# A change to a kernel

A Trainium2 kernel in Tile. Each change is traced through the code before it is run; then its result is given, and at the end why.

## The inputs

From the reference program:

~~~python
D_MODEL = 1024
BATCH = 1
SEQ = 512
DEPTH = 1
PLE_DIM = 256
RMS_EPS = 1e-6
ROPE_THETA = 10000.0
RET_HEADS = 8
RET_DK = D_MODEL // RET_HEADS
RET_DV = 2 * RET_DK
RET_CHUNK = 128
RET_QK_W = RET_HEADS * RET_DK
RET_V_W = RET_HEADS * RET_DV
NSA_HEADS = 16
NSA_GROUPS = 2
NSA_HPG = NSA_HEADS // NSA_GROUPS
NSA_DH = 64
NSA_Q_W = NSA_HEADS * NSA_DH
NSA_KV_W = NSA_GROUPS * NSA_DH
NSA_GATE_W = 3 * NSA_HEADS
CMP_LEN = 32
CMP_STRIDE = 16
CMP_HIDDEN = 256
SEL_BLOCK = 64
SEL_TOPN = 8
WINDOW = 512
NSA_QBLOCK = 64
FORCE_SCORE = 1e6
NEG_INF = -1e30
MLP_HIDDEN = 4 * D_MODEL
IN_SPLITS = [RET_QK_W, RET_QK_W, RET_V_W, RET_V_W, NSA_Q_W] + [NSA_KV_W] * 6 + [NSA_GATE_W]
D_IN = sum(IN_SPLITS)
kernel_name = "hybrid_retention_nsa_gated_block"
_drawn_inputs = setup_inputs
def setup_inputs(seed: int = 0) -> dict:
    key = jax.random.key(seed)
    ks = jax.random.split(key, 24)
    nrm = lambda k, shape, fan_in: jax.random.normal(k, shape, jnp.float32) * (fan_in ** -0.5)
    gain = lambda k, shape: 1.0 + 0.02 * jax.random.normal(k, shape, jnp.float32)
    L = DEPTH
    offs = jax.random.randint(ks[2], (BATCH, 1), 0, 1024, dtype=jnp.int32)
    return {
        "x": jax.random.normal(ks[0], (BATCH, SEQ, D_MODEL), jnp.float32),
        "p": jax.random.normal(ks[1], (DEPTH, BATCH, SEQ, PLE_DIM), jnp.float32),
        "positions": offs + jnp.arange(SEQ, dtype=jnp.int32)[None, :],
        "norm_mix_g": gain(ks[3], (L, D_MODEL)),
        "w_in": nrm(ks[4], (L, D_MODEL, D_IN), D_MODEL),
        "ret_gn_g": gain(ks[5], (L, RET_V_W)),
        "w_ret_o": nrm(ks[6], (L, RET_V_W, D_MODEL), RET_V_W),
        "cmp_pe_k": 0.1 * jax.random.normal(ks[7], (L, CMP_LEN, NSA_DH), jnp.float32),
        "cmp_k_w1": nrm(ks[8], (L, CMP_LEN * NSA_DH, CMP_HIDDEN), CMP_LEN * NSA_DH),
        "cmp_k_w2": nrm(ks[9], (L, CMP_HIDDEN, NSA_DH), CMP_HIDDEN),
        "cmp_pe_v": 0.1 * jax.random.normal(ks[10], (L, CMP_LEN, NSA_DH), jnp.float32),
        "cmp_v_w1": nrm(ks[11], (L, CMP_LEN * NSA_DH, CMP_HIDDEN), CMP_LEN * NSA_DH),
        "cmp_v_w2": nrm(ks[12], (L, CMP_HIDDEN, NSA_DH), CMP_HIDDEN),
        "w_nsa_o": nrm(ks[13], (L, NSA_Q_W, D_MODEL), NSA_Q_W),
        "w_merge_gate": nrm(ks[14], (L, D_MODEL, 2 * D_MODEL), D_MODEL),
        "w_out": nrm(ks[15], (L, D_MODEL, D_MODEL), D_MODEL),
        "norm_mlp_g": gain(ks[16], (L, D_MODEL)),
        "w_mlp_up": nrm(ks[17], (L, D_MODEL, MLP_HIDDEN), D_MODEL),
        "w_mlp_down": nrm(ks[18], (L, MLP_HIDDEN, D_MODEL), MLP_HIDDEN),
        "norm_ple_g": gain(ks[19], (L, D_MODEL)),
        "w_ple_gate": nrm(ks[20], (L, D_MODEL, D_MODEL), D_MODEL),
        "w_ple_proj": nrm(ks[21], (L, PLE_DIM, D_MODEL), PLE_DIM),
        "norm_final_g": gain(ks[22], (D_MODEL,)),
    }
def setup_inputs(seed=0):
    import zlib
    import numpy as np
    out = dict(_drawn_inputs(seed))
    spreads = {}
    factors = {'norm_mix_g': 4.362,
     'ret_gn_g': 8.0,
     'cmp_pe_k': 22.559,
     'cmp_pe_v': 30.16,
     'norm_mlp_g': 12.611,
     'norm_ple_g': 200.0,
     'norm_final_g': 22.487,
     'w_ple_gate': 21.688,
     'p': 8.0,
     'w_ple_proj': 8.0}
    for name, (base, spread) in spreads.items():
        noise = np.random.default_rng([zlib.crc32(name.encode()), seed]).standard_normal(out[name].shape)
        drawn = base * np.exp(spread * noise) if base else spread * noise
        out[name] = __import__('jax').numpy.asarray(drawn.astype(out[name].dtype))
    for name, factor in factors.items():
        out[name] = (out[name] * factor).astype(out[name].dtype)
    return out
~~~

## The kernel

This version passes the check below. Parts that the changes do not touch are left out, as marked.

~~~python
from contextlib import ExitStack
import numpy as np
import concourse.bass as bass
import concourse.tile as tile
from concourse import mybir
F32 = mybir.dt.float32
F32R = mybir.dt.float32r
I32 = mybir.dt.int32
AF = mybir.ActivationFunctionType
ALU = mybir.AluOpType
AX = mybir.AxisListType
PSUM = bass.MemoryType.PSUM
P = 128
S = 512
D = 1024
KT = D // P
NH = 8
NQ = 4
EPS = 1e-6
NEG = -1e30
GELU_C = 0.7978845608028654
MAGIC = 1.5 * 2.0**23
MAGIC_HI = 1.5 * 2.0**33
TWO_PI_1 = 6.28125
TWO_PI_2 = 0.00193500518798828125
TWO_PI_3 = 6.283185307179586 - TWO_PI_1 - TWO_PI_2
HALF_SHUFFLE = [(j + 16) % 32 for j in range(32)]
C_ID, C_CADD, C_C01 = 0, 128, 256
C_INVR, C_SGNR, C_INVN, C_SGNN = 288, 289, 291, 292
C_COLS = 294
G_MIX, G_MLP, G_PLE, G_GN = 0, 8, 16, 24
class Piece:
    def __init__(self, src, n=1024, width=512, keep=None):
        self.src, self.n, self.width = src, n, width
        self.keep = keep
        self.raw, self.hi, self.lo = None, {}, {}
    def parts(self, c0=0, c1=None):
        return [(self, i) for i in range(c0 // self.width, -(-(c1 or self.n) // self.width))] if self.width else [(self, 0)]
    def cols(self, c0, c1):
        i = c0 // self.width
        c = slice(c0 - i * self.width, c1 - i * self.width)
        return self.hi[i][:, c], self.lo[i][:, c]
class Item:
# ... lines 44 to 50 stand in the diff
    a, b = list(a), list(b)
    while a or b:
        if not b or (a and ca / ta <= cb / tb):
            ca += a[0].cost
            out.append(a.pop(0))
        else:
            cb += b[0].cost
            out.append(b.pop(0))
    return out
class Op:
    def __init__(self, eng, cost, fn, deps=(), prio=0.0, take=(), give=()):
        self.eng, self.cost, self.fn, self.deps, self.prio = eng, cost, fn, [d for d in deps if d], prio
        self.take, self.give = tuple(take), tuple(give)
        self.end = None
def arrange(ops, rings):
    lag = {"pe": 0.2, "act": 0.15, "dve": 0.15, "pool": 0.15, "dma": 0.0}
    free = dict.fromkeys(lag, 0.0)
    ring = {tag: [] for tag in rings}
    slot, out = {}, []
    ops = list(ops)
    while ops:
        best = None
        for i, op in enumerate(ops):
            t, ok = free[op.eng], True
            for d in op.deps:
                if d.end is None:
                    ok = False
                    break
                t = max(t, d.end + (lag[d.eng] if d.eng != op.eng else 0.06))
            if not ok:
                continue
            for tag in op.take:
                k = len(ring[tag]) - rings[tag]
                if k >= 0:
                    if ring[tag][k] is None:
                        ok = False
                        break
                    t = max(t, ring[tag][k])
            if ok and (best is None or (t, op.prio) < best[:2]):
                best = t, op.prio, i
        t, _, i = best
        op = ops.pop(i)
        op.end = free[op.eng] = t + op.cost
        for tag in op.take:
            slot[tag, op] = len(ring[tag])
            ring[tag].append(None)
        for tag, taker in op.give:
            ring[tag][slot[tag, taker]] = op.end + lag[op.eng]
        out.append(op)
    return out
def layer_kernel(tc: tile.TileContext, a: dict, out: bass.AP):
    with ExitStack() as ctx:
        _layer_kernel(ctx, tc, a, out)
def _layer_kernel(ctx, tc, a, out):
    nc = tc.nc
    pe, act, dve, pool, sp = nc.tensor, nc.scalar, nc.vector, nc.gpsimd, nc.sync
    ctx.enter_context(tc.manual_schedule())
    open_pools = {}
    P_ = {}
    def open_(name, **kw):
        g = tc.tile_pool(name=name, reuse_waits="tile", **kw)
        P_[name] = g.__enter__()
        open_pools[name] = g
        return P_[name]
    def close(*names):
        for n in names:
            open_pools.pop(n).__exit__(None, None, None)
    const = open_("const", bufs=1)
    wp = open_("wp", bufs=2)
    sm = open_("sm", bufs=2)
    dram = open_("dram", bufs=1, space=bass.MemoryType.DRAM)
    psp = open_("psp", bufs=1, space=PSUM)
    def bank(tag, shape=(P, S)):
        return psp.tile(list(shape), F32, tag=tag, name="ps_" + tag, bufs={"s": 2, "t": 2}.get(tag, 1))
    psp.tile([P, 2 * S], F32, tag="s", name="ps_s", bufs=2)
    order, pieces_ = [], []
# ... lines 127 to 133 stand in the diff
            sp.dma_start(p.raw, p.src)
    def split(n, low=True, eng=dve):
# ... lines 136 to 142 stand in the diff
        if not p.width:
            return
        c = slice(i * p.width, min((i + 1) * p.width, p.n))
        if i not in p.hi:
            p.hi[i] = part_tile(p, i, c, "hi")
            act.activation(p.hi[i], p.raw[:, c], AF.Copy)
# ... lines 149 to 155 stand in the diff
        while issued[0] < len(pieces_) and (issued[0] < 3 or pieces_[issued[0] - 3] in done):
            issue(pieces_[issued[0]])
    def defer(fn):
        deferred.append(fn)
    def run(items):
        for it in items:
            order.extend(it.parts)
        for p, _ in order:
            if p not in pieces_:
                pieces_.append(p)
        n = 0
        for it in items:
            for _ in it.parts:
                if not it.apart:
                    split(n)
                n += 1
            if it.pe:
                it.pe()
            for p, _ in it.parts:
# ... lines 175 to 182 stand in the diff
                for fn in [deferred.pop(0) for _ in range(len(deferred))]:
                    fn()
            if it.post:
                it.post()
    def mm3(ps, sh, sl, mh, ml, first, last):
        pe.matmul(ps, sh, mh, start=first, stop=False)
        pe.matmul(ps, sh, ml, start=False, stop=False)
        pe.matmul(ps, sl, mh, start=False, stop=last)
    def dense(tag, pieces, xs, post, nsub=2, off=0):
        st = {}
        get, nk = xs
        mats = [(pieces[(k + off) // 8], (k + off) % 8 * P, k) for k in range(nk)]
        its, seen = [], set()
        for part in np.array_split(np.arange(nk), nsub):
            mine = [mats[i] for i in part]
            new = []
            for p, c, _ in mine:
                for q in p.parts(c, c + P):
                    if q not in seen:
                        seen.add(q)
                        new.append(q)
            def go(mine=mine):
                if "ps" not in st:
                    st["ps"] = bank(tag)
                x = get()
                for p, c, k in mine:
                    mm3(st["ps"], *p.cols(c, c + P), *x[k], k == 0, k == nk - 1)
            fin = (lambda: post(st["ps"])) if part[-1] == nk - 1 else None
            its.append(Item(0.65 * len(mine), go, fin, new))
        return its
    def rsqrt(v, n, tag, eng=dve):
        yi = sm.tile([P, n], I32, tag=tag + "y", name="rs_y")
        q = sm.tile([P, n], F32, tag=tag + "q", name="rs_q")
        r = sm.tile([P, n], F32, tag=tag + "r", name="rs_r")
        y = yi.bitcast(F32)
        dve.tensor_scalar(yi, v.bitcast(I32), -0.5, float(0x5F3759DF), op0=ALU.mult, op1=ALU.add)
        def then(o, x, c, op, z):
            if eng is pool:
                eng.tensor_single_scalar(x, x, c, op=op)
                eng.tensor_tensor(o, x, z, op=ALU.mult)
            else:
                eng.scalar_tensor_tensor(o, x, c, z, op0=op, op1=ALU.mult)
        eng.tensor_tensor(q, y, y, op=ALU.mult)
        eng.tensor_tensor(q, q, v, op=ALU.mult)
        eng.tensor_scalar(r, q, 0.375, -1.25, op0=ALU.mult, op1=ALU.add)
        eng.tensor_tensor(r, r, q, op=ALU.mult)
        then(y, r, 1.875, ALU.add, y)
        eng.tensor_tensor(q, y, y, op=ALU.mult)
        then(q, q, -0.5, ALU.mult, v)
        then(y, q, 1.5, ALU.add, y)
        return y
    def parts(pool_, t, tag, name, late=False, **kw):
        hi = pool_.tile(list(t.shape), F32R, tag=tag + "h", name=name + "h", **kw)
        lo = pool_.tile(list(t.shape), F32R, tag=tag + "l", name=name + "l", **kw)
        act.activation(hi, t, AF.Copy)
        low = lambda: dve.tensor_tensor(lo, t, hi.bitcast(F32), op=ALU.subtract)
        if late:
            defer(low)
        else:
            low()
        return hi, lo
    T = {"blk": {}}
    cst = const.tile([P, C_COLS], F32, name="cst")
    gains = const.tile([P, 40], F32, name="gains")
    ident = cst[:, C_ID : C_ID + P]
    ident_r = const.tile([P, P], F32R, name="ident_r")
    mask_r = const.tile([P, 256], F32R, name="mask_r")
    ones = const.tile([P, 2], F32, name="ones")
    half_pi = const.tile([P, 1], F32, name="half_pi")
    gate = const.tile([P, NQ, 48], F32, name="gate")
    pp_dram = dram.tile([P, NQ, D], F32, name="pp_dram")
    def token_rstd(accs, tag):
        def sums():
            ps = bank("t")
# ... lines 257 to 260 left out
        def after():
            v = sm.tile([P, NQ], F32, tag=tag + "v", name="v")
            dve.tensor_scalar(v, T["ss"][:, 0 : 2 * NQ].rearrange("p (t o) -> p t o", o=2)[:, :, 0], 1.0 / D, EPS, op0=ALU.mult, op1=ALU.add)
            T[tag] = rsqrt(v, NQ, tag)
        return Item(0.3, sums, after)
    def over_partitions(tag, dst):
        def go():
            T["bc"] = bank("t")
            for t in range(NQ):
                pe.matmul(T["bc"][:, t * P : (t + 1) * P], T[tag][:, t : t + 1].broadcast_to([P, P]), ident, start=True, stop=True)
        return Item(0.9, go, lambda: act.activation(dst(), T["bc"], AF.Copy))
    items = []
    add = items.append
    def table(pool_, name, ci, cs, tmp):
# ... lines 275 to 289 left out
        def ends():
            ang, kk, _, _ = T[name]
# ... lines 292 to 300 left out
    def load_positions(t):
        for i in range(2):
            sp.dma_start(t[64 * i : 64 * i + 64], a["positions"][:, i * (S // 2) : (i + 1) * (S // 2)].broadcast_to([64, S // 2]))
# ... lines 304 to 308 left out
    w_pp = [Piece(a["w_ple_proj"][i]) for i in range(2)]
    NV = 304
    w_nv = [Piece(a["w_nvg"][:, 3 * c : min(3 * c + 3, KT), :].rearrange("p k n -> p (k n)"), NV * min(3, KT - 3 * c), NV) for c in range(3)]
    def start():
# ... lines 313 to 329 left out
        for k in range(2):
            sp.dma_start(pT[:, k, :], a["pT"][:, k, :])
            if k == 0:
                issue(w_pp[0])
        for k in range(0, KT, 2):
            sp.dma_start(xT[:, k : k + 2, :], a["xT"][:, k : k + 2, :])
        issue(w_pp[1])
        sp.dma_start(cst, a["consts"])
        sp.dma_start(gains, a["gains"])
# ... lines 339 to 342 left out
        T["p"] = [parts(ap, pT[:, k, :], f"p{k}", "p") for k in range(2)]
# ... lines 344 to 359 left out
    for nh in range(2):
        for t in range(NQ):
            def go(nh=nh, t=t):
                w = w_pp[nh]
                T["pp"] = bank(("d", "v")[t % 2])
# ... lines 365 to 367 left out
            def post(nh=nh, t=t):
                sb = P_["a0"].tile([P, S], F32, tag="pps", name="pp_sb", bufs=8)
                if nh == 0 and t % 2:
# ... lines 371 to 373 left out
                sp.dma_start(pp_dram[:, t, nh * S : (nh + 1) * S], sb)
                if nh == 0 and t < 3:
                    square_x(2 * t)
                    square_x(2 * t + 1)
            early = {(0, 0): w_pp[0].parts(), (0, 2): w_pp[1].parts(), (1, 1): [(w_nv[0], 0), (w_nv[0], 1)]}
            add(Item(1.3, go, post, early.get((nh, t), ()), 0))
            if (nh, t) == (1, 0):
# ... lines 381 to 413 left out
    for k in range(KT):
        add(Item(0, None, lambda k=k: make_h(k + 2) if k + 2 <= KT else None))
        def go(k=k):
            if k == 0:
                T["nv"] = [bank(x, (P, NV)) for x in ("d", "v", "s", "s")]
# ... lines 419 to 422 left out
        add(Item(1.5, go, post_nv if k == KT - 1 else None, w_nv[k // 3].parts(k % 3 * NV, (k % 3 + 1) * NV) if k > 1 else (), 2))
    def cmp_start():
# ... lines 425 to 428 left out
        sp.dma_start(T["pes"], a["cmp_pe"])
        sp.dma_start(T["w2"], a["cmp_w2"])
        T["mask"] = n1.tile([P, 256], F32, tag="gl1", name="mask")
        sp.dma_start(T["mask"], a["mask"])
# ... lines 433 to 458 left out
    def post_key(br):
        def post(ps):
            t1 = rope_nsa(ps, 0.125)
            for g in range(2):
                r_ = slice(64 * g, 64 * g + 64)
                o_ = slice(64 * (1 - g), 64 * (1 - g) + 64)
                src = t1[r_].rearrange("p (b j) -> p b j", b=NQ)
                d1 = T["kc1"][g][:, 32:].rearrange("p (b r j) -> p b r j", b=NQ, r=2)[:, :, br, :]
                d2 = T["kc2"][g][:, 32:].rearrange("p (b r j) -> p b r j", b=NQ, r=2)[:, :, br, :]
                act.activation(d1[r_], src, AF.Copy)
                act.activation(d1[o_], src, AF.Copy)
                pool.tensor_tensor(d2[r_], src, d1[r_].bitcast(F32), op=ALU.subtract)
                pool.tensor_tensor(d2[o_], src, d1[r_].bitcast(F32), op=ALU.subtract)
        return post
    vc = dense("t", [Piece(a["w_nsa"][1])], hs, post_vc)
    items += [vc[0], table_n[1], vc[1], Item(0, lambda: close("nw", "a0"))]
    items += dense("t", [Piece(a["w_nsa"][0])], hs, post_kc)
    items += dense("d", [Piece(a["w_nsa"][2])], hs, post_key(0))
    items += dense("v", [Piece(a["w_nsa"][3])], hs, post_key(1))
    def compress(i):
        w1 = [Piece(a["cmp_w1"][i, c], width=0) for c in range(4)]
        st = {}
        its = []
        for c in range(4):
            def go(c=c):
                if c == 0:
                    st["pc"] = bank("st"[i])
                for j in range(4):
                    jj = 4 * c + j
                    pe.matmul(st["pc"][0:62, 0:256], T["blk"][i][:, jj, 0:62], w1[c].raw[:, j * 256 : (j + 1) * 256], start=jj == 0, stop=jj == 15)
# ... lines 489 to 499 left out
            its.append(Item(1.7, go, post, w1[c].parts()))
# ... lines 501 to 505 left out
        its.append(Item(0, None, gelu))
        def turn():
            st["pt"] = bank("t", (P, 2, 64))
# ... lines 509 to 513 left out
        its.append(Item(0.3, turn, turned))
        def second():
            p2 = st["p2"] = bank("t", (P, 2, 64))
# ... lines 517 to 540 left out
        its.append(Item(0.3, second, store))
# ... lines 542 to 549 left out
    R = [dict() for _ in range(NH)]
    def rope_ret(h, which):
        def post(ps):
# ... lines 553 to 560 left out
            R[h][which] = parts(rw, t1, "r" + which, "r" + which, late=True)
        return post
    def head_dense(h):
        its = []
        def dec():
            R[h]["sil"] = P_["rw"].tile([P, 2, S], F32, tag="sil", name="sil", bufs=2)
        its.append(Item(0, dec))
        for e in range(2):
# ... lines 569 to 572 left out
            its += dense("dv"[e], [Piece(a["w_ret_qkg"][h, 2 + e])], hs, post_g)
        wv = [Piece(a["w_ret_v"][h, c]) for c in range(2)]
# ... lines 575 to 585 left out
        for k2 in range(4):
            def go(k2=k2):
                if k2 == 0:
                    R[h]["pv"] = [bank("d", (P, 2, 256)), bank("v", (P, 2, 256))]
                if k2 == 2:
                    R[h]["dec"] = P_["rw"].tile([P, S], F32, tag="dec", name="dec")
                    sp.dma_start(R[h]["dec"], a["decay"][h])
# ... lines 593 to 597 left out
            its.append(Item(2.6, go, post_v if k2 == 3 else None, [(wv[k2 // 2], k2 % 2)]))
        its += dense("t", [Piece(a["w_ret_qkg"][h, 0])], hs, rope_ret(h, "q"))
        its += dense("t", [Piece(a["w_ret_qkg"][h, 1])], hs, rope_ret(h, "k"))
        return its
    def head_core(h):
        r = R[h]
        r["in"] = []
        its = []
        def inner(m2):
            def go():
                r["pi"] = [bank("t"), bank("t")]
# ... lines 609 to 613 left out
            def post():
                for i in range(2):
# ... lines 616 to 619 left out
                    r["in"].append(parts(P_["rw"], t[:, :n], f"in{mb}", "in", late=True))
            return Item(0.8, go, post)
        its += [inner(0), inner(1)]
        def go():
            po = r["po"] = bank("s", (P, NQ, 256))
# ... lines 625 to 630 left out
        def post():
# ... lines 632 to 640 left out
            rs = rsqrt(ve, NQ, "gn", pool)
            on = r["on"] = P_["rw"].tile([P, NQ, 256], F32, tag="on", name="on")
# ... lines 643 to 646 left out
        its.append(Item(3.3, go, post))
        def turn():
            r["pt"] = bank("s", (P, 2, S))
# ... lines 650 to 652 left out
        def gated():
            r["ret"] = []
            for e in range(2):
# ... lines 656 to 662 left out
                r["ret"].append((hi, lo))
        its.append(Item(0.9, turn, gated))
        return its
    def ret_out(pr):
        its = []
        for n2 in range(KT // 2):
            p = Piece(a["w_ret_o"][pr, n2])
# ... lines 670 to 679 left out
    def mixed(dense_items, core_items, at=(2, 3, 5, 8)):
        o, core, n = [], dict(zip(at, core_items)), 0
        for it in dense_items:
            o.append(it)
            if it.cost > 2:
                n += 1
                if n in core:
                    o.append(core.pop(n))
        return o + list(core.values())
    d0 = head_dense(0)
    items.append(Item(0, ret_start))
    c1, c0 = compress(1), compress(0)
    steps = [[x] for x in c1[:5] + c0[:1] + c1[5:6] + c0[1:2] + c1[6:] + c0[2:]]
    n = 0
    for it in d0:
        add(it)
        if it.cost > 2:
            if steps:
                items += steps.pop(0)
# ... lines 699 to 701 left out
            elif n == 6:
                add(table_r[1])
            n += 1
    for h in range(1, NH):
        its = mixed(head_dense(h), head_core(h - 1))
        if h == 1:
            i = [i for i, it in enumerate(its) if it.cost > 2]
            for k, st in reversed(list(enumerate(steps))):
                its[i[2 * k + 1] + 1 : i[2 * k + 1] + 1] = st
            its.append(Item(0, lambda: close("n1")))
        items += its
        if h % 2 == 0:
            items += ret_out(h // 2 - 1)
# ... lines 715 to 732 left out
    def q_items(i, tag):
        def post(ps):
            for fn in q_rope(i // 2, i % 2, lambda: ps):
                fn()
        return dense(tag, [Piece(a["w_nsa"][4 + i])], hs, post)
    add(Item(0, lambda: open_("q", bufs=2)))
    items += mixed(sum((q_items(i, "dv"[i % 2]) for i in range(3)), []), head_core(NH - 1), (2, 3, 4, 6))
    add(Item(0, lambda: close("rw")))
    items += weave(q_items(3, "t"), ret_out(3))
# ... lines 742 to 748 left out
    class Unit:
        def __init__(self, quad, qt):
            self.quad, self.qt, self.g = quad, qt, quad // 2
            self.qs = slice(qt * P, (qt + 1) * P)
            self.nk = (qt + 1) * P
            self.blocks = [(kb, br) for kb in range(qt + 1) for br in range(2)]
            if qt == 3:
                self.spans, self.base = [(0, 512, 32), (512, 1024, 544)], 0
            else:
                self.spans, self.base = [(224, 512, 0)] + ([(512, 512 + 256 * qt, 288)] if qt else []), 256
            self.t, self.pt = {}, {}
# ... lines 760 to 766 left out
        def scores(self, j):
            qc = q_cat[self.quad]
            k1, k2 = T["kc1"][self.g], T["kc2"][self.g]
            if j == 0:
                self.begin()
                if self.qt == 3:
                    self.pc = bank("t", (P, 4, 32))
# ... lines 774 to 776 left out
            s = self.s[j] = bank("s", (P, 2 * S))
# ... lines 778 to 787 left out
        def maxima(self, j):
# ... lines 789 to 792 left out
            elif j == 0:
# ... lines 794 to 825 left out
        def turn_c(self):
            self.ptc = bank("t")
# ... lines 828 to 834 left out
        def out_c(self):
            self.po = bank("v")
            pe.matmul(self.po, T["vcmp"][:, self.g, :], self.pch, start=True, stop=False)
        def turn(self, i):
            kb, br = self.blocks[i]
            self.t[i] = bank("t")
# ... lines 841 to 846 left out
        def low(self, i):
            lo = P_["aw"].tile([P, S], F32R, tag="ptl", name="ptl", bufs=2)
            dve.tensor_tensor(lo, self.t[i], self.pt[i][0].bitcast(F32), op=ALU.subtract)
            self.pt[i].append(lo)
        def out(self, i):
            kb, br = self.blocks[i]
            w = T["vcat"][:, br, self.g, kb, :]
            hi, lo = self.pt.pop(i)
# ... lines 855 to 865 left out
        def ops(self, index, q_ready, before):
            out = []
            def op(*x, **kw):
                out.append(Op(*x, prio=index, **kw))
# ... lines 870 to 872 left out
            cols = sum(hi - lo for lo, hi, _ in self.spans)
            tag = f"pr{qt}"
            s, mx, ex = [], [], []
            for j in range(4):
                first = j == 0
                s.append(op("pe", cols / 1200 + 0.11 + 0.85 * (first and qt == 3), lambda j=j: self.scores(j), q_ready + s[-1:],
                            take=["s"] + [tag] * first + ["t"] * (first and qt == 3)))
                mx.append(op("dve", 0.07 + self.nk / 480 + (0.1 if qt < 3 else 0.2 * first), lambda j=j: self.maxima(j), s[-1:],
                             give=[("t", s[0])] * (first and qt == 3)))
                ex.append(op("act", 2 * m, lambda j=j: self.exponentials(j), mx[-1:], give=[("s", s[-1])]))
# ... lines 883 to 887 left out
            tc_ = op("pe", 0.44, self.turn_c, [gated, before], take=["t"])
            hc = op("act", 0.48, self.high_c, [tc_], take=["pch"])
            lc = op("dve", 0.6, self.low_c, [hc], give=[("t", tc_)])
            last = op("pe", 0.22, self.out_c, [lc], take=["v"], give=[("pch", hc)])
            first, t = last, tc_
            for i in range(nb):
                t = op("pe", 0.44, lambda i=i: self.turn(i), [scale[i], t], take=["t"], give=[(tag, s[0])] * (i == nb - 1))
                hi = op("act", 0.48, lambda i=i: self.high(i), [t], take=["pth"])
                lo = op("dve", 0.6, lambda i=i: self.low(i), [hi], take=["ptl"], give=[("t", t)])
                last = op("pe", 0.43, lambda i=i: self.out(i), [lo, last], give=[("pth", hi), ("ptl", lo)])
            low = op("act", 0.48, self.take_low, [last], take=["ol"])
            op("dve", 0.67, self.take_sum, [low], give=[("ol", low), ("v", first)])
            return out, s, t
    def fill_ops(p, prio, post):
        st = {}
        out = []
        def op(*x, prio=prio, **kw):
            out.append(Op(*x, prio=prio, **kw))
            return out[-1]
        raw = op("dma", 3.5, None, take=["raw"])
        his, los = [], []
        for i in range(2):
            his.append(op("act", 0.52, lambda i=i: split_part(p, i, False), [raw], take=["hi"], prio=prio - 2))
            los.append(op(("pool", "dve")[i], (1.23, 0.6)[i], lambda i=i: split_part(p, i, True, (pool, dve)[i]), his[-1:] + los[-1:], take=["lo"], give=[("raw", raw)] * i, prio=prio - 2))
        last = None
        for k, it in enumerate(dense("d", [p], hs, lambda ps: st.update(ps=ps), 8)):
            i = k // 4
            last = op("pe", 0.65, it, [los[i], last], take=["d"] * (k == 0), give=[("hi", his[i]), ("lo", los[i])] * (k % 4 == 3))
            if k == 0:
                first = last
        post(op, lambda: st["ps"], last, first)
        return out
    def gate_ret(n, prio):
        o = lambda: T["o_ret"][:, n, :]
        def post(op, ps, last, first):
            th = op("act", 0.48, lambda: act.activation(ps(), ps(), AF.Tanh, scale=0.5), [last])
            op("dve", 0.66, lambda: dve.scalar_tensor_tensor(o(), ps(), 1.0, o(), op0=ALU.add, op1=ALU.mult), [th], give=[("d", first)])
        return fill_ops(Piece(a["w_merge_gate"][n]), prio, post)
    th = {}
    def gate_nsa(n, prio):
# ... lines 928 to 930 left out
        def post(op, ps, last, first):
            op("act", 0.48, lambda: tanh(ps), [last], give=[("d", first)])
        return fill_ops(Piece(a["w_merge_gate"][8 + n]), prio, post)
    q_done = {0: [], 1: [], 2: [], 3: []}
    q_taken = {}
    def q_fill(i, prio):
        quad, pr = i // 2, i % 2
        def post(op, ps, last, first):
            rope, hi, lo = q_rope(quad, pr, ps)
            r = op("dve", 2.0, rope, [last], take=["nr"], give=[("d", first)])
            x = op("pool", 1.25, None, [r])
            h = op("act", 1.04, hi, [x], take=["q"] * (pr == 0))
            if pr == 0:
                q_taken[quad] = h
            q_done[quad].append(op("pool", 2.46, lo, [h], give=[("nr", r)]))
        return fill_ops(Piece(a["w_nsa"][4 + i]), prio, post)
# ... lines 947 to 949 left out
    for quad in (0, 1):
        q_taken[quad] = Op("dma", 0.0, None, take=["q"])
    ops = [q_taken[0], q_taken[1]] + sum(fill, [])
    scored, turned = {}, None
    for i, u in enumerate(units):
        mine, s_, turned = u.ops(i, q_done[u.quad], turned)
        ops += mine
        scored.setdefault(u.quad, []).extend(s_)
    for quad, s_ in scored.items():
        ops.append(Op("dma", 0.0, None, s_, give=[("q", q_taken[quad])]))
    rings = {"s": 2, "t": 2, "v": 1, "d": 1, "pth": 2, "ptl": 2, "pch": 1, "ol": 1, "raw": 3, "hi": 4, "lo": 4, "nr": 1, "q": 2}
    rings.update({f"pr{qt}": 1 for qt in range(NQ)})
    for op in arrange(ops, rings):
        if isinstance(op.fn, Item):
            op.fn.apart, op.fn.look, op.fn.cost = True, 0, 0
            add(op.fn)
        elif op.fn:
            add(Item(0, op.fn))
# ... lines 968 to 980 left out
    def nsa_parts(quad):
        for p in range(2):
            T["nsa_p"].append(parts(P_["np"], T["nsa"][quad][:, p, :], f"n{quad}{p}", "np"))
    def gate_items(n):
# ... lines 985 to 987 left out
        return dense(next_bank(), [Piece(a["w_merge_gate"][8 + n])], hs, post)
    def merge_items(n):
        def post_m(ps):
# ... lines 991 to 997 left out
            ms.append((hi, lo))
        return dense(next_bank(), [Piece(a["w_nsa_o"][n])], (lambda: T["nsa_p"], KT), post_m)
    for q, it in enumerate(gate_items(3) + gate_items(3 + 1)):
        items += [it, Item(0, None, lambda q=q: nsa_parts(q))]
    for n in range(KT):
        items += merge_items(n)
        if n + 3 + 2 < KT:
            items += gate_items(n + 3 + 2)
# ... lines 1006 to 1010 left out
        T["rb1"] = xp.tile([P, S], F32, name="rb1")
        open_("ew", bufs=2)
    add(Item(0, out_start))
    def gained(n, g, acc):
        hi, lo = T["gx"][n]
        x = T["x1"][n]
        gc = gains[:, g + n : g + n + 1]
        act.activation(hi, x, AF.Copy, scale=gc)
        dve.scalar_tensor_tensor(lo, x, gc, hi.bitcast(F32), op0=ALU.mult, op1=ALU.subtract)
        if n == 0:
            T[acc] = P_["ew"].tile([P, S], F32, tag="acc", name="acc")
            act.activation(T[acc], x, AF.Square)
        else:
            sq = P_["ew"].tile([P, S], F32, tag="sq", name="sq")
            act.activation(sq, x, AF.Square)
            dve.tensor_tensor(T[acc], T[acc], sq, op=ALU.add)
    for n in range(KT):
        def load_x(n=n):
            T["xs", n] = P_["ew"].tile([P, S], F32, tag="xs", name="xs")
            sp.dma_start(T["xs", n], a["xT"][:, n, :])
        def post_x(ps, n=n):
            dve.tensor_tensor(T["x1"][n], ps, T["xs", n], op=ALU.add)
            gained(n, G_MLP, "acc1")
        add(Item(0, load_x))
        items += dense(next_bank(), [Piece(a["w_out"][n])], (lambda: ms, KT), post_x)
    gxs = (lambda: T["gx"], KT)
    hid = {}
    def up(hf, i):
        def post(ps):
            t = P_["ew"].tile([P, S], F32, tag="t1", name="relu")
            dve.scalar_tensor_tensor(t, ps, 0.0, T["rb1"], op0=ALU.max, op1=ALU.mult)
            hi = P_["hid"].tile([P, S], F32R, tag=f"hh{i}", name="hh")
            lo = P_["hid"].tile([P, S], F32R, tag=f"hl{i}", name="hl")
            act.activation(hi, t, AF.Square)
            dve.tensor_tensor(t, t, t, op=ALU.mult)
            dve.tensor_tensor(lo, t, hi.bitcast(F32), op=ALU.subtract)
            hid[hf, i] = hi, lo
        return dense(("d", "v", "s", "s")[i % 4], [Piece(a["w_mlp_up"][16 * hf + i])], gxs, post)
    def down(hf, n):
        def post(ps):
            x = T["x1"][n]
            dve.tensor_tensor(x, ps, x, op=ALU.add)
            if hf == 1:
                gained(n, G_PLE, "acc2")
        ps_ = [Piece(a["w_mlp_down"][hf, n, c]) for c in range(2)]
        return dense(("d", "v", "s", "s")[n % 4], ps_, (lambda: [hid[hf, i] for i in range(16)], 16), post, 4)
    bc = over_partitions("n1", lambda: T["rb1"])
    ups = [up(0, i) for i in range(16)]
    posts = []
    for u in ups[:2]:
        posts.append(u[-1].post)
        u[-1].post = None
    def mlp_start():
        close("mp", "th", "nf", "nx", "h")
        fp = open_("fp", bufs=1, side="right")
        T["ppf"] = fp.tile([P, NQ, D], F32, name="pp")
        T["gf"] = fp.tile([P, D], F32, name="gf")
        T["x2t"] = fp.tile([P, NQ, D], F32, name="x2t")
        T["ss2"] = fp.tile([P, NQ, 3], F32, name="ss2")
        open_("hid", bufs=1, side="right")
    def load_pp():
        sp.dma_start(T["ppf"], pp_dram)
        sp.dma_start(T["gf"], a["norm_final_g"].broadcast_to([P, D]))
    add(Item(0, mlp_start))
    items += ups[0] + [token_rstd(("acc1",), "n1")] + ups[1] + [bc, Item(0, None, posts[0]), Item(0, None, posts[1])]
    items += sum(ups[2:], [])
    items += sum((down(0, n) for n in range(KT)), [])
    add(Item(0, load_pp))
    items += sum((up(1, i) for i in range(16)), [])
    items += sum((down(1, n) for n in range(KT)), [])
# ... lines 1081 to 1086 stand in the diff
        def go():
            T["xt"] = bank("t")
            for k in range(4):
                pe.transpose(T["xt"][:, k * P : (k + 1) * P], T["x1"][4 * f2 + k][:, t * P : (t + 1) * P], ident)
        return Item(0.44, go, lambda: dve.tensor_tensor(T["x2t"][:, t, f], T["xt"], T["ppf"][:, t, f], op=ALU.add))
    def rhalf():
        T["rh"] = sm.tile([P, NQ], F32, tag="rh", name="rh")
        dve.tensor_scalar_mul(T["rh"], T["n2"], 0.5)
    pw = {}
    def finish(t, c0, c1, ps, col):
        f = slice(c0, c1)
        x = lambda: T["x2t"][:, t, f]
        st = {}
        def gate_():
            st["th"] = P_["ew"].tile([P, S], F32, tag="t1", name="pth")
            act.activation(st["th"][:, : c1 - c0], ps(), AF.Tanh, scale=T["rh"][:, t : t + 1])
        def take():
            th = st["th"][:, : c1 - c0]
            dve.tensor_tensor(th, th, T["ppf"][:, t, f], op=ALU.mult)
            dve.tensor_tensor(x(), x(), th, op=ALU.add)
        def square():
            sq = P_["ew"].tile([P, S], F32, tag="sq", name="sq")
            act.activation(sq[:, : c1 - c0], x(), AF.Square, accum_out=T["ss2"][:, t, col : col + 1])
            pool.tensor_tensor(x(), x(), T["gf"][:, f], op=ALU.mult)
        return gate_, take, square
    def deliver(t, cols):
        ss = T["ss2"][:, t, :]
        v = sm.tile([P, 1], F32, tag="fv", name="fv")
# ... lines 1115 to 1121 stand in the diff
        for i in range(2):
            sp.dma_start(out[t * P : (t + 1) * P, i * S : (i + 1) * S], o[:, i * S : (i + 1) * S])
    w_pg = [[Piece(a["w_ple_gate"][nh, c], keep="fw" if nh else None) for c in range(4)] for nh in range(2)]
    def ple(nh, t, k, ps, c0=0, c1=S):
        kk = k % 2
        w = w_pg[nh][k // 2].cols(kk * S + c0, kk * S + c1)
        mm3(ps[:, : c1 - c0], T["gx"][k][0][:, t * P : (t + 1) * P], T["gx"][k][1][:, t * P : (t + 1) * P], *w, k == 0, k == KT - 1)
    first = []
    for k in range(KT):
        for t in range(NQ):
            def go(k=k, t=t):
                if k == t == 0:
# ... lines 1134 to 1163 stand in the diff
    k, n = w.shape
    return w.reshape(k // D, KT, P, n // P, P).transpose(0, 3, 2, 1, 4).reshape(k // D, n // P, P, KT * P)
def _wide(w, n, kt):
    k, m = w.shape
    return w.reshape(k // (P * kt), kt, P, m // n, n).transpose(3, 0, 2, 1, 4).reshape(m // n, k // (P * kt), P, kt * n)
def _constants():
    c = np.zeros((P, C_COLS), np.float32)
    i = np.arange(P)
    c[:, C_ID : C_ID + P] = np.eye(P)
    causal = np.where(i[None, :] <= i[:, None], 0.0, NEG).astype(np.float32)
    n = np.arange(32)
    for qt in range(NQ):
        seen = 16 * n[None, :] + 31 <= (qt * P + i)[:, None]
        c[:, C_CADD + 32 * qt : C_CADD + 32 * qt + 32] = np.where(seen, 0.0, NEG)
        if qt == 0:
            c[:, C_C01 : C_C01 + 32] = seen
    def inv(dim):
        e = np.arange(0, dim, 2, dtype=np.float32) / np.float32(dim)
        return (10000.0 ** -(e.astype(np.float64))).astype(np.float32)
    c[:, C_INVR] = inv(128)[i % 64]
    c[:, C_SGNR] = 1.0
    c[:, C_SGNR + 1] = -1.0
    c[:, C_INVN] = inv(64)[(i % 64) // 32 * 16 + i % 16]
    c[:, C_SGNN] = c[:, C_SGNN + 1] = np.where(i % 32 < 16, -1.0, 1.0)
    m = np.arange(P)[:, None]
    j = np.arange(S)[None, :]
    decay = np.stack([np.where(j >= m, (1.0 - 2.0 ** (-5.0 - h)) ** np.maximum(j - m, 0), 0.0) * 128**-0.5 for h in range(NH)])
    return c, np.concatenate([causal, causal], 1), decay.astype(np.float32)
def layout(x, p, positions, norm_mix_g, w_in, ret_gn_g, w_ret_o, cmp_pe_k, cmp_k_w1, cmp_k_w2, cmp_pe_v, cmp_v_w1, cmp_v_w2,
           w_nsa_o, w_merge_gate, w_out, norm_mlp_g, w_mlp_up, w_mlp_down, norm_ple_g, w_ple_gate, w_ple_proj, norm_final_g):
    c, mask, decay = _constants()
    w = w_in[0]
    col = np.cumsum([0, 1024, 1024, 2048, 2048, 1024] + [128] * 6 + [48])
    rq, rk, rv, rg, nq, kc, vc, ksl, vsl, kw, vw, ng = (w[:, s:e] for s, e in zip(col[:-1], col[1:]))
    perm = np.concatenate([np.arange(0, 16), np.arange(32, 48), np.arange(16, 32), np.arange(48, 64)])
    def rot(v):
        return v.reshape(D, -1, 64)[:, :, perm].reshape(D, -1)
    def cols(v):
        return v.reshape(-1, P).T
    def w1(v, pm):
        return v.reshape(16, 2, 64, 256)[:, :, pm, :].reshape(16, P, 256).reshape(4, 4, P, 256).transpose(0, 2, 1, 3).reshape(4, P, 1024)
    def pe_(v, pm):
        return v.reshape(16, 2, 64)[:, :, pm].reshape(16, P).T
    def w2(v):
        return np.concatenate([v, v], 1).reshape(2, P, P).transpose(1, 0, 2)
    ident = np.arange(64)
    rqk = np.stack([_tiles(rq)[0], _tiles(rk)[0]], 1)
    rgt = _tiles(rg)[0].reshape(NH, 2, P, 1024)
    return {
        "consts": c,
        "mask": mask,
        "decay": decay,
        "gains": np.concatenate([cols(norm_mix_g[0]), cols(norm_mlp_g[0]), cols(norm_ple_g[0]), cols(ret_gn_g[0])], 1),
        "positions": positions.reshape(1, S),
        "xT": x[0].T.reshape(KT, P, S).transpose(1, 0, 2),
        "pT": p[0, 0].T.reshape(2, P, S).transpose(1, 0, 2),
        "w_ple_proj": _wide(w_ple_proj[0], S, 2)[:, 0],
        "w_ret_qkg": np.concatenate([rqk, rgt], 1),
        "w_ret_v": _wide(rv, 256, 4),
        "w_ret_o": w_ret_o[0].reshape(4, 4, P, 4, 2, P).transpose(0, 3, 2, 4, 1, 5).reshape(4, 4, P, 1024),
        "w_nsa": _tiles(np.concatenate([rot(kc), vc, rot(ksl), rot(kw), rot(nq)], 1))[0],
        "w_nvg": np.concatenate([vsl, vw, ng], 1).reshape(KT, P, 304).transpose(1, 0, 2),
        "cmp_pe": np.stack([pe_(cmp_pe_k[0], perm), pe_(cmp_pe_v[0], ident)], 1),
        "cmp_w1": np.stack([w1(cmp_k_w1[0], perm), w1(cmp_v_w1[0], ident)]),
        "cmp_w2": np.stack([w2(cmp_k_w2[0][:, perm]), w2(cmp_v_w2[0])], 1),
        "w_nsa_o": _tiles(w_nsa_o[0])[0],
        "w_merge_gate": _tiles(w_merge_gate[0])[0],
        "w_out": _tiles(w_out[0])[0],
        "w_mlp_up": _tiles(w_mlp_up[0])[0],
        "w_mlp_down": _tiles(w_mlp_down[0]).reshape(2, 2, KT, P, 1024).transpose(0, 2, 1, 3, 4),
        "w_ple_gate": _wide(w_ple_gate[0], S, 2),
        "norm_final_g": norm_final_g.reshape(1, D),
    }
def kernel(**inputs):
# ... lines 1238 to 1241 left out
    for name, v in layout(**{k: np.asarray(v) for k, v in inputs.items()}).items():
# ... lines 1243 to 1250 left out
~~~

## The check

Each version is built for the chip and then run in the instruction-level simulator with its race detector on. The run must end, and the outputs must be finite and agree with the reference within bounds. A version can fail by a data race, a semaphore race, a deadlock, NaN or inf, wrong values, a read of memory that it has not written, or a refusal by the build. The simulator fills memory that was never written with NaN and refuses most reads of bytes that still belong to an earlier tile. Tile gives a tile its slot at its first write; tiles of one tag take their slots in the order in which the code first writes them, while other ready work may be reordered; a deadlock over slots is found when the kernel is built.

## Change 1, to the kernel above

~~~diff
--- before.py
+++ after.py
@@ -44,7 +44,7 @@
     def __init__(self, cost, pe=None, post=None, parts=(), look=None, apart=False):
         self.cost, self.pe, self.post, self.parts = cost, pe, post, tuple(parts)
         self.apart = apart
-        self.look = (4 - sum(not p.keep for p, _ in self.parts) if self.parts else 0) if look is None else look
+        self.look = (4 - len(self.parts) if self.parts else 0) if look is None else look
 def weave(a, b):
     ta, tb = sum(i.cost for i in a) or 1, sum(i.cost for i in b) or 1
     out, ca, cb = [], 0.0, 0.0
@@ -127,7 +127,11 @@
     deferred = []
     done, issued = set(), [0]
     def issue(p):
-        if p.raw is None:
+        if p.keep:
+            if p.raw is None:
+                p.raw = P_[p.keep].tile([P, p.n], F32, name="raw_kept")
+                sp.dma_start(p.raw, p.src)
+        elif p.raw is None:
             assert pieces_[issued[0]] is p
             issued[0] += 1
             p.raw = wp.tile([P, p.n], F32, tag="raw", name="raw", bufs=3)
@@ -136,7 +140,7 @@
         split_part(*order[n], low, eng)
     def part_tile(p, i, c, tag):
         if p.keep:
-            return P_[p.keep].tile([P, c.stop - c.start], F32R, name=f"{tag}_{pieces_.index(p)}_{i}")
+            return P_[p.keep].tile([P, c.stop - c.start], F32R, name=f"{tag}_kept")
         return wp.tile([P, c.stop - c.start], F32R, tag=tag, name=tag, bufs=4)
     def split_part(p, i, low=True, eng=dve):
         issue(p)
@@ -149,7 +153,7 @@
         if low and i not in p.lo:
             p.lo[i] = part_tile(p, i, c, "lo")
             eng.tensor_tensor(p.lo[i], p.raw[:, c], p.hi[i].bitcast(F32), op=ALU.subtract)
-            if c.stop == p.n:
+            if c.stop == p.n and not p.keep:
                 used(p)
     def used(p):
         done.add(p)
@@ -175,8 +179,8 @@
                 if not p.width:
                     used(p)
             ahead, j = it.look, n
-            while ahead and j < len(order) and order[j][0].raw and order[j][0].keep in (None, *open_pools):
-                ahead -= bool(order[j][0].width) and not order[j][0].keep
+            while ahead and j < len(order) and order[j][0].raw:
+                ahead -= bool(order[j][0].width)
                 split(j, ahead > 0)
                 j += 1
             if it.pe and it.cost > 0.25:
@@ -1081,6 +1085,8 @@
     def ple_start():
         close("hid")
         open_("fw", bufs=1, side="right")
+        for p in w_pg[1]:
+            issue(p)
     add(Item(0, ple_start))
     def turn_x(t, f2):
         f = slice(f2 * S, (f2 + 1) * S)
@@ -1115,7 +1121,7 @@
         dve.tensor_scalar(v, ss[:, 0:1], 1.0 / D, EPS, op0=ALU.mult, op1=ALU.add)
         for c in range(1, cols):
             dve.scalar_tensor_tensor(v, ss[:, c : c + 1], 1.0 / D, v, op0=ALU.mult, op1=ALU.add)
-        r = rsqrt(v, 1, "fn")
+        r = rsqrt(v, 1, "fn", pool if t < NQ - 1 else dve)
         o = P_["ew"].tile([P, D], F32, tag="o", name="o")
         act.activation(o[:, 0:S], T["x2t"][:, t, 0:S], AF.Copy, scale=r[:, 0:1])
         dve.tensor_scalar_mul(o[:, S:], T["x2t"][:, t, S:], r[:, 0:1])
@@ -1134,30 +1140,36 @@
                     for i, x in enumerate(("d", "v", "s", "s")):
                         pw[0, i] = bank(x)
                 ple(0, t, k, pw[0, t])
-            first.append(Item(0.65, go, None, [(w_pg[t // 2][k // 2], k % 2)] if t % 2 == 0 else ()))
+            first.append(Item(0.65, go, None, [(w_pg[0][k // 2], k % 2)] if t == 0 else ()))
+            if k > 1 and t % 2:
+                first.append(Item(0.0, None, lambda i=2 * (k - 2) + t // 2: split_part(w_pg[1][i // 2], i % 2, True, pool)) if 2 * (k - 2) + t // 2 < 8 else Item(0))
     turns = [turn_x(t, f2) for f2 in range(2) for t in range(NQ)]
     items += weave(first[:16], turns[:4])
     items += [token_rstd(("acc2",), "n2"), Item(0, None, rhalf)]
     items += weave(first[16:], turns[4:])
-    behind = []
+    behind, late = [], []
+    def finished(steps, *after):
+        gate_, take, square = steps
+        behind.extend([gate_] + late + [take])
+        late[:] = [square, *after]
     for t in range(NQ):
-        behind += [Item(0, None, f) for f in finish(t, 0, S, lambda t=t: pw[0, t], 0)]
+        finished(finish(t, 0, S, lambda t=t: pw[0, t], 0))
+    banks = iter("ttdvs")
     for t in range(NQ):
         for c0, c1 in ([(0, S)] if t < NQ - 1 else [(0, S // 2), (S // 2, S)]):
             for k2 in range(4):
                 def go(t=t, c0=c0, c1=c1, k2=k2):
                     if k2 == 0:
-                        pw[1, t, c0] = bank("t")
+                        pw[1, t, c0] = bank(next(banks))
                     for k in (2 * k2, 2 * k2 + 1):
                         ple(1, t, k, pw[1, t, c0], c0, c1)
                 add(Item(1.3, go))
                 for _ in range(2):
                     if behind:
-                        add(behind.pop(0))
-            behind += [Item(0, None, f) for f in finish(t, S + c0, S + c1, lambda t=t, c0=c0, n=c1 - c0: pw[1, t, c0][:, :n], 1 + (c0 > 0))]
-            if c1 == S:
-                behind.append(Item(0, None, lambda t=t: deliver(t, 2 + (t == NQ - 1))))
-    items += behind
+                        add(Item(0, None, behind.pop(0)))
+            after = [lambda t=t: deliver(t, 2 + (t == NQ - 1))] if c1 == S else []
+            finished(finish(t, S + c0, S + c1, lambda t=t, c0=c0, n=c1 - c0: pw[1, t, c0][:, :n], 1 + (c0 > 0)), *after)
+    items += [Item(0, None, f) for f in behind + late]
     run(items)
     close("fw", "fp", "ew", "xp", "psp", "dram", "sm", "wp", "const")
 def _tiles(w):
~~~

### Trace

1. The diff, in order.
- `Item.look`: counts all parts instead of only unkept ones.
- `issue`: a kept piece allocates `raw_kept`, `[P, 1024]` F32, from pool `fw`, and loads it on `sp`, outside the `issued` window.
- `part_tile`: a kept part's name goes from `f"{tag}_{pieces_.index(p)}_{i}"` to `f"{tag}_kept"`. No tag and no `bufs` are given.
- `split_part`: `used(p)` is skipped for kept pieces.
- Look-ahead in `run`: the tests on `keep` are removed.
- `ple_start`: issues the four pieces of `w_pg[1]`.
- `deliver`: `rsqrt` runs on `pool` for t < 3.
- `first`: only `w_pg[0]` is in the parts; added items split `w_pg[1]` with `pool`.
- Tail: the gate, take, square and deliver order changes; banks come from `"ttdvs"`.

2. Item accounting. Do the four kept pieces disturb the window? They are no longer in any item's `parts`, so neither `order` nor `pieces_` contains them. Their branch of `issue` bypasses `assert pieces_[issued[0]] is p`, and `done` is not touched. The ordinary pieces keep their order. `w_pg[0]` has parts (piece k//2, k%2) for k=0..7 at t=0, eight in all, matching the eight values of `k` that `ple(0, ...)` reads. The window closes.

3. Are all eight parts of `w_pg[1]` split before use? `i = 2*(k-2)+t//2`: k=2 gives 0, 1; k=3 gives 2, 3; k=4 gives 4, 5; k=5 gives 6, 7; k=6 and 7 give `Item(0)`. The conditional chooses between two Items, so index 8 is never called. All splits precede the first `ple(1, 0, ...)`. The weave drops nothing: `first[:16]` and `first[16:]` cover the whole list. Writers exist, at least by Python object.

4. Capacity of the new tiles. If each kept tile had its own bytes, raw would take 4 x 4096, hi 8 x 2048 and lo 8 x 2048, 49152 B per partition. `hid`, closed just before, had 32 tiles of 2048 B, 65536 B. Growth is inside what was released on the same side, so space is not the question. The number of slots is.

5. How many slots do the kept names have? `fw` is opened with `bufs=1`. A tile without a tag takes its name as its default tag, and tiles of one tag share `bufs` slots. The printed code is consistent with this: `cst`, `gains`, `ones` and `half_pi` live together in `const` with `bufs=1`, no tags, and distinct names; wherever a name repeats, as with `raw`, `hi` or `pps`, a tag and a slot count govern the sharing. The former kept name contained the piece and part indices, which gave sixteen distinct tags. The new one gives only `hi_kept` and `lo_kept`, one slot each, and `raw_kept` one slot for four pieces.

6. Does `raw_kept` with one slot already stall? In `ple_start` the load of piece 0 takes the slot; the load of piece 1 needs it free, after the two splits of piece 0 on ACT and Pool. Those are on other engines, but the `sp` queue waits there, and later `w_pg[0]` loads sit behind it. Whether that alone closes a cycle depends on the following parts, taken next.

7. `hi_kept` by hand. Item i=0 runs `act.activation(p.hi[0], p.raw[:, 0:512], AF.Copy)`, the first write of the first `hi_kept`, which takes the only slot. Item i=1 runs the same line for part 1 and needs a slot. The first tile is released only after its last reader. Its matmul readers are `ple(1, t, 0, ...)` for t=0, 1, 2 and the two halves of t=3. The matmuls are issued in program order, and `ple(1, 0, 1, ...)`, which reads part 1's hi, comes before `ple(1, 1, 0, ...)`, which reads part 0's hi again. So the write of hi part 1 waits for the t=3 read of part 0; that read stands behind the t=0 read of part 1; that read waits for the write of hi part 1. This is a closed cycle. `lo_kept` has the same cycle through `pool.tensor_tensor`.

8. Can a reordering open it? The readers of part 0 at t=1..3 cannot move before the matmuls of t=0 under `manual_schedule`. Every t reads every part, with far more parts (8) than slots (1). The order of first writes of a tag is fixed by the code, so no other choice of holder exists. The cycle does not depend on timing.

9. Tail banks, briefly. `pw[0]` holds d, v, s, s. `pw[1]` takes t, t, d, v, s. Each of the five groups drains eight entries of `behind`; the four `pw[0]` gates lie within the first eleven entries, so they are traced inside the first two groups, before the third group takes `d`. `s` is allocated in the fifth group. Transposes and `token_rstd` have finished with `t` in program order. This closes.

10. Tail data order. `finished` yields gate, the previous square and deliver, then take. Deliver(t) follows all squares of t, since the first-half squares are queued earlier. `t1` has two slots and only one `th` is outstanding per gate and take pair. This closes.

11. Pool `rsqrt`: operands `v`, `y`, `q`, `r` are `sm` tiles in SBUF; the integer seed stays on `dve`, and the `pool` branch of `then` splits the fused op into two. The Trainium skill's GPSIMD page bars PSUM, and none is touched. The new split likewise reads `raw` and `hi` in SBUF. Both are legal.

12. Weighing. The accounting, tail order, banks and Pool operands hold. The shared untagged names in a one-slot pool produce a slot cycle on every schedule, which would be found while the kernel is built. The one remaining doubt is whether an explicit `name` sets the default tag; the old indexed names support that it does. The forecast is a deadlock over `hi_kept`, `lo_kept` or, first met, `raw_kept`.

Verdict before the run: it deadlocks (chance of passing: 10 in 100).

### Result

The version deadlocked.

~~~text
DeadlockException: Deadlock detected!
Tile raw_kept_11131 (needed by I-11132, InstDMACopy from kernel.py::133) is waiting for a slot of tag 'raw_kept' (without tag= or offset=, a tile's tag is its name) of pool 'fw' (bufs=1); all of that tag's slots are held by raw_kept_11129.
Tile hi_kept_11217 (needed by I-11218, InstActivation from kernel.py::152) is waiting for a slot of tag 'hi_kept' (without tag= or offset=, a tile's tag is its name) of pool 'fw' (bufs=1); all of that tag's slots are held by hi_kept_11201.
If the tiles on a line above must be live at the same time, raise bufs= for their tag or give some of them another tag.
  line 1259, in kernel: with tile.TileContext(nc) as tc:
~~~

## Trying a fix

Steps 5 to 7 found it: raw_kept_11129 holds the one slot that raw_kept_11131 needs, and hi_kept_11201 the one hi_kept_11217 needs. The lo_kept name has the same slip. Four raw and eight hi and lo slots are owed; old indexed names fail, as pieces_ lacks kept pieces.

~~~diff
--- before.py
+++ after.py
@@ -130,5 +130,5 @@
         if p.keep:
             if p.raw is None:
-                p.raw = P_[p.keep].tile([P, p.n], F32, name="raw_kept")
+                p.raw = P_[p.keep].tile([P, p.n], F32, tag="raw_kept", name="raw_kept", bufs=4)
                 sp.dma_start(p.raw, p.src)
         elif p.raw is None:
@@ -141,5 +141,5 @@
     def part_tile(p, i, c, tag):
         if p.keep:
-            return P_[p.keep].tile([P, c.stop - c.start], F32R, name=f"{tag}_kept")
+            return P_[p.keep].tile([P, c.stop - c.start], F32R, tag=f"{tag}_kept", name=f"{tag}_kept", bufs=8)
         return wp.tile([P, c.stop - c.start], F32R, tag=tag, name=tag, bufs=4)
     def split_part(p, i, low=True, eng=dve):
~~~

Four pieces get four raw slots, and their eight parts get eight hi and eight lo slots, so no kept tile waits for another. The pool grows to 16384 + 16384 + 16384 = 49152 bytes per partition, under the 65536 that hid released on the same side. The remaining risk is a fault in the reordered tail that the deadlock hid; its banks and finish order recount cleanly, so that risk weighs little. Chance of passing: 90 in 100.

The patched version passed the check.

The pass confirms that four raw slots and eight slots each for high and low parts are enough, and that the deadlock hid no second fault that the check finds; the patched version was not run on a chip. It does not show that four raw slots are owed, since a raw tile is read only by the splits of its two parts. The patch cures the fault and keeps the early loads, the Pool splits and the tail order. It gives up only the space that step 4 had counted. Distinct names per piece and part at the same two lines would also do. Neither edit was tested alone.

## Why change 1 failed

The deciding rule is in the message: "without tag= or offset=, a tile's tag is its name". Tiles of one pool that must live together therefore need either different tags, which for tiles without `tag=` or `offset=` means different names, or enough `bufs` under one tag. Before the change the kept parts had indexed names, and raw tiles came from `wp` with `tag="raw"` and `bufs=3`, issued inside the window that `done` moves on.

On a chip. The build stops while the instructions are being ordered, so no program exists and nothing reaches a chip.

The trace in hindsight. The forecast was right. Step 7 decided it, by setting the one slot of `hi_kept` against the matmul order; step 5 supplied the tag rule.

Step 9 is false in "Each of the five groups drains eight entries of `behind`". Recounted, the groups drain 8, 6, 4, 4 and 4. Its conclusion stands, since the four `pw[0]` gates are entries 1, 3, 6 and 9 and so fall in the first two groups.

Step 5 is false in calling `pps` a repeated name: the name is `pp_sb` and `pps` is the tag.

Step 6 is false in placing later `w_pg[0]` loads behind the wait on `sp`. The look-ahead of the last `down(1, 7)` item splits the whole first piece of `w_pg[0]`, so `used` issues the fourth and last of those loads before `ple_start` runs.

The message settles the doubt of step 12, whether a name sets the default tag. Whether `raw_kept` alone would close a cycle, left open in step 6, was not run. The patched version keeps the tail order, banks and Pool operands that steps 9 to 11 cleared.

To carry over. When a change renames tiles that carry no tag, count how many tiles of one pool that now share a name must be live at once, each until its last use, and compare that with their own `bufs`, or with the pool's `bufs` where they give none.
